# A change to a kernel

A Trainium2 kernel in Tile. Each change is traced through the code before it is run; then its result is given, and at the end why.

## The inputs

From the reference program:

~~~python
D_MODEL = 1024
BATCH = 1
SEQ = 512
DEPTH = 2
GRID_W = 64
CTX_LEN = 256
A_WIDTH = 512
B_WIDTH = 512
A_CONV = 3
B_CONV = 31
AB_IN = 3 * A_WIDTH + 2 * B_WIDTH
AB_OUT = A_WIDTH + B_WIDTH
N_HEADS = 16
N_KV_HEADS = 4
HEAD_DIM = 64
Q_GROUP = N_HEADS // N_KV_HEADS
Q_W = N_HEADS * HEAD_DIM
KV_W = N_KV_HEADS * HEAD_DIM
WINDOW = 128
BLOCK = 128
ROPE_THETA = 10000.0
D_FF = 2816
FFN_CONV = 3
EPS = 1e-6
NEG_INF = -1e30
N_EVEN = (DEPTH + 1) // 2
N_ODD = DEPTH // 2
kernel_name = 'hybrid_conv_swa_diffusion_block'
_drawn_inputs = setup_inputs
def setup_inputs(seed: int = 0) -> dict:
    key = jax.random.key(seed)
    ks = jax.random.split(key, 22)
    def nrm(k, shape, s):
        return jax.random.normal(k, shape, jnp.float32) * s
    return {
        'x': nrm(ks[0], (BATCH, SEQ, D_MODEL), 1.0),
        'c': nrm(ks[1], (BATCH, D_MODEL), 1.0),
        'ctx': nrm(ks[2], (BATCH, CTX_LEN, D_MODEL), 1.0),
        'c_ctx': nrm(ks[3], (D_MODEL,), 1.0),
        'w_mod': nrm(ks[4], (DEPTH, D_MODEL, 6 * D_MODEL), 0.5 * D_MODEL ** -0.5),
        'b_mod': nrm(ks[5], (DEPTH, 6 * D_MODEL), 0.02),
        'norm_mix': 1.0 + nrm(ks[6], (DEPTH, D_MODEL), 0.02),
        'norm_ffn': 1.0 + nrm(ks[7], (DEPTH, D_MODEL), 0.02),
        'w_in_ab': nrm(ks[8], (N_EVEN, D_MODEL, AB_IN), D_MODEL ** -0.5),
        'conv_a': nrm(ks[9], (N_EVEN, A_CONV, A_WIDTH), A_CONV ** -0.5),
        'conv_b': nrm(ks[10], (N_EVEN, B_CONV, B_WIDTH), B_CONV ** -0.5),
        'conv_b_bias': nrm(ks[11], (N_EVEN, B_WIDTH), 0.02),
        'ln_b_gain': 1.0 + nrm(ks[12], (N_EVEN, B_WIDTH), 0.02),
        'ln_b_bias': nrm(ks[13], (N_EVEN, B_WIDTH), 0.02),
        'w_out_ab': nrm(ks[14], (N_EVEN, AB_OUT, D_MODEL), AB_OUT ** -0.5),
        'w_qkv': nrm(ks[15], (N_ODD, D_MODEL, Q_W + 2 * KV_W), D_MODEL ** -0.5),
        'w_o': nrm(ks[16], (N_ODD, Q_W, D_MODEL), Q_W ** -0.5),
        'sinks': nrm(ks[17], (N_ODD, N_HEADS), 1.0),
        'w_up': nrm(ks[18], (DEPTH, D_MODEL, 2 * D_FF), D_MODEL ** -0.5),
        'w_conv_ffn': nrm(ks[19], (DEPTH, FFN_CONV, 2 * D_FF), FFN_CONV ** -0.5),
        'w_down': nrm(ks[20], (DEPTH, D_FF, D_MODEL), D_FF ** -0.5),
        'final_norm': 1.0 + nrm(ks[21], (D_MODEL,), 0.02),
    }
def setup_inputs(seed=0):
    import zlib
    import numpy as np
    out = dict(_drawn_inputs(seed))
    spreads = {}
    factors = {'ctx': 23.688,
     'norm_mix': 5.568,
     'norm_ffn': 37.984,
     'conv_b_bias': 64.0,
     'ln_b_gain': 200.0,
     'ln_b_bias': 200.0,
     'sinks': 8.0,
     'final_norm': 20.318,
     'c_ctx': 8.0,
     'w_qkv': 8.0,
     'w_o': 8.0}
    for name, (base, spread) in spreads.items():
        noise = np.random.default_rng([zlib.crc32(name.encode()), seed]).standard_normal(out[name].shape)
        drawn = base * np.exp(spread * noise) if base else spread * noise
        out[name] = __import__('jax').numpy.asarray(drawn.astype(out[name].dtype))
    for name, factor in factors.items():
        out[name] = (out[name] * factor).astype(out[name].dtype)
    return out
~~~

## The kernel

This version passes the check below. Parts that the changes do not touch are left out, as marked.

~~~python
from collections import deque
from contextlib import ExitStack, contextmanager, nullcontext
from functools import partial
import numpy as np
import concourse.bacc as bacc
import concourse.bass as bass
import concourse.tile as tile
from concourse import mybir
from concourse.bass_utils import run_bass_kernel_spmd
F32 = mybir.dt.float32
BF16 = mybir.dt.bfloat16
F32R = mybir.dt.float32r
I32 = mybir.dt.int32
AF = mybir.ActivationFunctionType
ALU = mybir.AluOpType
PSUM = bass.MemoryType.PSUM
P = 128
DM = 1024
KT = DM // P
# ... lines 20 to 27 stand in the diff
NH = 16
NKV = 4
NB = 4
EPS = 1e-6
NEG = -1e30
SCALE = HD ** -0.5
LAT = (0, SEQ)
CTXS = (C0, T)
HALVES = [(0, SEQ // 2), (SEQ // 2, SEQ)]
CB_TAPS = 31
# ... lines 38 to 43 stand in the diff
for _name, _w in (
    ("cc", 16), ("bmod", 96), ("nmix", 16), ("nffn", 16), ("fin", 8), ("conva", 12), ("convb", 124),
    ("convbb", 4), ("lng", 4), ("lnb", 4), ("wcf", 264),
):
    PARAMS[_name] = (_n, _n + _w)
    _n += _w
NPAR = _n
class Kern:
    def __init__(self, tc, a, out):
        self.tc, self.nc, self.a, self.out = tc, tc.nc, a, out
    def run(self):
        with ExitStack() as ctx:
            self.pool = lambda name, bufs=1, **k: ctx.enter_context(self.tc.tile_pool(name=name, bufs=bufs, **k))
# ... lines 57 to 60 left out
            self.turn(self.psum(ps, "psa", {"slot": (4, 1024)})["slot"])
            for s in self.slots:
                self.gap(s)
            with self.phase("start") as ph:
                h, sl = self.start(ph)
            with self.phase("mix") as self.ph:
                self.layer0_output(self.layer0_input(h, sl))
            with self.phase("ffn0") as self.ph:
                self.ffn(0, [LAT, CTXS], 6)
            with self.phase("attn") as self.ph:
# ... lines 71 to 76 left out
                core = ExitStack()
                self.core = core.enter_context(self.phase("core", "right"))
                o = self.attention(*heads)
            wide.close()
            self.turn(self.psum(ps, "psd", {"slot": (4, 512)})["slot"] + self.ps["av"] + self.ps["pt"])
            with self.phase("h1") as self.act:
# ... lines 83 to 89 stand in the diff
    def psum(self, stack, name, tiles):
        pool = stack.enter_context(self.tc.tile_pool(name=name, bufs=1, space=PSUM, reuse_waits="tile"))
        return {t: [pool.tile([P, w], F32, name=f"{t}{i}") for i in range(n)] for t, (n, w) in tiles.items()}
    @contextmanager
    def phase(self, name, side="left"):
        with self.tc.tile_pool(name=name, bufs=1, side=side, reuse_waits="tile") as p:
            yield p
    def setup(self):
        nc, a = self.nc, self.a
# ... lines 99 to 105 stand in the diff
        nc.sync.dma_start(self.par, a["par"])
        self.ident = self.cst.tile([P, P], F32, name="ident")
        nc.sync.dma_start(self.ident, a["ident"])
        self.onesm = self.cst.tile([P, P], F32, name="onesm")
        nc.vector.memset(self.onesm, 1.0)
        self.ones2 = self.cst.tile([P, 2], F32, name="ones2")
        nc.vector.memset(self.ones2, 1.0 / DM)
        self.ones2b = self.cst.tile([P, 2], F32, name="ones2b")
        nc.vector.memset(self.ones2b, 2.0 / DM)
        self.mod = self.cst.tile([P, 2, 48, 2], F32, name="mod")
        self.gain = self.cst.tile([P, 4, KT, 2], F32, name="gain")
        self.csil = self.cst.tile([P, KT, 2], F32, name="csil")
        nc.scalar.activation(self.csil, self.p("cc").rearrange("p (k c) -> p k c", c=2), AF.Silu)
    def p(self, name):
        lo, hi = PARAMS[name]
        return self.par[:, lo:hi]
    def turn(self, slots):
        self.slots, self.slot_i = slots, 0
    def taken(self):
        s = self.slot()
        i = self.slot_i % len(self.slots)
        return s, (self.slots[i:] + self.slots[:i])[:-1]
    def slot(self):
        s = self.slots[self.slot_i % len(self.slots)]
        self.slot_i += 1
        return s
    def split(self, src, hi, lo):
        self.act_mark = self.nc.scalar.copy(hi, src)
        self.mark = self.nc.vector.tensor_tensor(lo, src, hi.bitcast(F32), op=ALU.subtract)
    def weights(self, dram, n=1024, into=None):
        raw = self.wts.tile([P, 1024], F32, name="wraw", tag="wraw", bufs=3)
        self.nc.sync.dma_start(raw[:, :n], dram)
        hi, lo = into or (self.wts.tile([P, 1024], F32R, name=t, tag=t, bufs=3) for t in ("whi", "wlo"))
        self.split(raw[:, :n], hi[:, :n], lo[:, :n])
        return hi, lo
    def spare(self, i, n=1024, tags=("whi", "wlo")):
        return [self.ph.tile([P, n], F32R, name=t, tag=f"{t}{i}") for t in tags]
    def mm3(self, out, w, k, xh, xl, first, last, more=False):
        hi, lo = (t[:, k * P:(k + 1) * P] for t in w)
        mm = partial(self.nc.tensor.matmul, skip_group_check=more)
        mm(out, lo, xh, start=first, stop=False)
        mm(out, hi, xl, start=False, stop=False)
        self.product = mm(out, hi, xh, start=False, stop=last)
    def gemm(self, out, w, rhs, lo, hi, ks=None, ends=None):
        first, last = ends or (0, len(rhs) - 1)
# ... lines 151 to 153 left out
    def wide_gemm(self, slot, w, rhs, segs, ks=None, ends=None):
        for lo, hi in segs:
            self.gemm(slot[:, lo:hi], w, rhs, lo, hi, ks, ends)
# ... lines 157 to 203 left out
            w = pool.tile([P, DM], F32, name="wmod", tag=tag, bufs=1)
# ... lines 205 to 214 left out
        self.todo.extend(partial(row, j) for j in range(j0, j0 + n))
# ... lines 216 to 222 left out
    def new_ss(self):
        self.ss = self.tmp.tile([P, DM], F32, name="ss", tag="ss", bufs=1)
    def square_in(self, k, lo, hi, sq=None):
# ... lines 226 to 229 left out
        if sq is None:
            sq = self.tmp.tile([P, T], F32, name="sq", tag="tA")[:, :hi - lo]
        nc.scalar.activation(sq, self.x[k][:, lo:hi], AF.Square)
        nc.vector.tensor_tensor(self.ss[:, lo:hi], self.ss[:, lo:hi], sq, op=ALU.add)
    def inverse(self, ss, chunks, ones2, comp, eng):
        nc = self.nc
        n = len(chunks)
        for i, c in enumerate(chunks):
            self.stats = nc.tensor.matmul(comp[:, 2 * i:2 * i + 2], ss[:, c:c + P], ones2, start=True, stop=True)
        v, y, t = (self.tmp.tile([P, 6], F32, name=g, tag=g)[:, :n] for g in ("rv", "ry", "rt"))
        means = comp[:, :2 * n].rearrange("p (n c) -> p n c", c=2)[:, :, 0:1].squeeze(2)
        self.means = nc.scalar.activation(v, means, AF.Copy, bias=EPS)
        eng.tensor_scalar(y.bitcast(I32), v.bitcast(I32), -0.5, float(0x5F3759DF), op0=ALU.mult, op1=ALU.add)
        for _ in range(3):
            eng.tensor_tensor(t, y, y, op=ALU.mult)
            eng.tensor_tensor(t, t, v, op=ALU.mult)
            eng.tensor_scalar(t, t, -0.5, 1.5, op0=ALU.mult, op1=ALU.add)
            eng.tensor_tensor(y, t, y, op=ALU.mult)
        return y
    def rstd(self, ss, segs, ones2, slot, eng=None, pool=None, project=None):
# ... lines 250 to 252 left out
        o = slot
        off = segs[0][0] - segs[0][0] % C0
        y = self.inverse(ss, chunks, ones2, o[:, segs[0][0] - off:segs[0][0] - off + 2 * n], eng or nc.gpsimd)
        d = (pool or self.tmp).tile([P, n, P], F32, name="rd", tag="rd", bufs=1)
# ... lines 257 to 259 left out
        if project:
            with self.tc.issue_after(self.stats.ins):
                next(project)
        i = 0
        with self.tc.issue_after(self.product.ins) if project else nullcontext():
            for lo, hi in segs:
                m = (hi - lo) // P
                nc.tensor.matmul(
# ... lines 268 to 274 stand in the diff
        lo, hi = segs[0][0], segs[-1][1]
        xr = self.tmp.tile([P, T], F32, name="xr", tag="tB")
        nc.vector.tensor_tensor(xr[:, lo:hi], self.x[k][:, lo:hi], r, op=ALU.mult)
        t = self.tmp.tile([P, T], F32, name="ht", tag="tC") if raw is None else raw(k, lo)
        for s0, s1 in segs:
            c = 0 if s0 < SEQ else 1
            if s0 == C0 and len(segs) > 1:
                s0 = SEQ
            gain, add = self.gain[:, n, k, c:c + 1], self.mod[:, l, shift * 8 + k, c:c + 1]
            if k < 2:
                nc.scalar.activation(h[k][0][:, s0:s1], xr[:, s0:s1], AF.Identity, scale=gain, bias=add)
                nc.vector.tensor_scalar(t[:, s0:s1], xr[:, s0:s1], gain, add, op0=ALU.mult, op1=ALU.add)
            else:
                nc.scalar.activation(t[:, s0:s1], xr[:, s0:s1], AF.Identity, scale=gain, bias=add)
        if k < 2:
            nc.vector.tensor_tensor(h[k][1][:, lo:hi], t[:, lo:hi], h[k][0][:, lo:hi].bitcast(F32), op=ALU.subtract)
        else:
            self.split(t[:, lo:hi], h[k][0][:, lo:hi], h[k][1][:, lo:hi])
    def modulated(self, h, r, n, l, shift, seg, raw=None):
        for k in range(KT):
            self.mod_in(h, k, r, n, l, shift, [seg], raw)
    def gate_in(self, k, acc, l, chunk, lo, hi):
        c = 0 if lo < SEQ else 1
        self.nc.vector.scalar_tensor_tensor(
            self.x[k][:, lo:hi], acc, self.mod[:, l, chunk * 8 + k, c:c + 1],
            self.x[k][:, lo:hi], op0=ALU.mult, op1=ALU.add,
        )
    def conv3(self, acc, u, w, n):
        nc = self.nc
        nc.scalar.activation(acc[:, :n], u[:, :n], AF.Copy, scale=w[:, 1:2])
        for o, i, j in ((slice(1, n), slice(0, n - 1), 0), (slice(0, n - 1), slice(1, n), 2)):
            nc.vector.scalar_tensor_tensor(acc[:, o], u[:, i], w[:, j:j + 1], acc[:, o], op0=ALU.mult, op1=ALU.add)
    def project(self, w, n, rhs, segs, l, chunk, ms=range(KT), lead=0, late=0, few=(), room={}):
        def close(m, acc, seg):
            self.gate_in(m, acc, l, chunk, *seg)
            self.square_in(m, *seg)
        nl = len(rhs)
        led = [(m, self.weights(w[m], n), self.places(segs)) for m in ms[:lead]]
        for ks in (range(nl - 1), range(nl - 1, nl)):
            for _, ww, accs in led:
                for acc, seg in zip(accs, segs):
                    self.gemm(acc, ww, rhs, *seg, ks)
        for m, _, accs in led:
# ... lines 318 to 320 left out
        for i, m in enumerate(ms[lead:]):
# ... lines 322 to 324 left out
            now = segs
            if m in ms[len(ms) - late:]:
                held.append((m, ww))
                now = segs[:1]
# ... lines 329 to 332 left out
        for i, (m, ww) in enumerate(held):
            if i in few:
                yield
            with self.tc.issue_after(last.ins):
                acc, = self.places(segs[1:])
# ... lines 338 to 340 left out
    def start(self, ph):
        nc, a = self.nc, self.a
        segs = [LAT, CTXS]
# ... lines 344 to 349 left out
        def piece(q):
            room = lambda _: ph.tile([P, 2, 512], F32, name="wmod", tag="wmod", bufs=14)
# ... lines 352 to 358 left out
        room = [[ph.tile([P, DM], F32R, name=t) for t in ("whi0", "wlo0")], None, None]
        first = [self.weights(a["w_in"][m], into=room[m]) for m in range(3)]
# ... lines 361 to 374 left out
        segs = [LAT, CTXS]
        self.cacc, self.taps, self.last, y = [None] * 4, [], None, [None] * 8
        self.glu(0, sl[0], sl[1])
        self.ahead = self.weights(a["w_in"][3])
# ... lines 379 to 388 left out
    def gates(self):
        def room(quarter):
            return self.ph.tile([P, 2, 512], F32, name="wmod", tag=("whi0", "wlo0")[quarter % 2])
        for i in range(6):
            slot = self.slot()
            yield from self.mod_piece(
                0, 16 + 4 * i, 20 + 4 * i, 0, self.a["wm1"][i], slot[:, 0:P], slot[:, 768:768 + P], room)
    def layer0_output(self, y):
        w, segs = self.a["w_out"], [LAT, CTXS]
# ... lines 398 to 400 left out
        first = [self.weights(w[m][:, half], 4 * P) for m in range(3)]
        with self.tc.issue_after(self.tapped.ins):
            first += [self.weights(w[m][:, half], 4 * P, place(m)) for m in range(3, KT)]
        slots = [self.slot() for _ in range(4)]
        self.turn(slots[1:])
        for s, ww in zip(self.slots[:2], first):
            self.wide_gemm(s, ww, y, segs, range(3), (0, 3))
        self.conv_norm(slots[0], y)
        with self.tc.issue_after(self.mean.ins):
            self.wide_gemm(self.slots[2], first[2], y, segs, range(3), (0, 3))
        for m in range(KT):
            with self.tc.issue_after(self.added.ins if m else self.centred.ins):
                s = self.slot()
                self.wide_gemm(s, first[m], y, segs, range(3 if m < 3 else 0, 4), (0, 3))
                for seg in segs:
                    self.gate_in(m, s[:, seg[0]:seg[1]], 0, 2, *seg)
# ... lines 417 to 419 left out
        room = {m: partial(place, m) for m in range(KT)}
        up = self.a["w_up"][0]
        project = self.project([w[m][:, 4 * P:] for m in range(KT)], 4 * P, y[4:], segs, 0, 2, late=KT, few=(2, 5), room=room)
        self.tokens_in_turn(segs, project, (1, 0, 3), [up[0, 0], up[0, 1], up[1, 0]], 3)
# ... lines 424 to 430 stand in the diff
        room = [None] * (len(rest) - len(room)) + list(room)
        self.pre += [self.weights(w, into=i) for w, i in zip(rest, room)]
        self.modulated(self.h, r, *norm, segs[0], raw)
        self.marks = self.mark, self.act_mark
        self.modulated(self.h, self.spread(segs[1]), *norm, segs[1], raw)
    def spread(self, seg, project=None):
        r = self.tmp.tile([P, SEQ], F32, name="r", tag="r", bufs=1)[:, :seg[1] - seg[0]]
# ... lines 438 to 443 left out
    def tap(self, n):
        for _ in range(n):
            left = [j for j, t in enumerate(self.taps) if t]
# ... lines 447 to 450 left out
            self.taps[self.last].popleft()()
    def do(self, n):
        for _ in range(min(n, len(self.todo))):
            self.todo.popleft()()
    def tile_in(self, m, h, segs):
        w = self.ahead
        if m < 19:
            self.ahead = self.weights(self.a["w_in"][m + 1])
        s = self.slot()
        self.wide_gemm(s, w, h, segs)
        self.tap(9)
        return s
    def glu(self, j, v, g):
        nc = self.nc
        sg = self.tmp.tile([P, T], F32, name="sg", tag="tB")
        sigmoid = nc.scalar.activation(sg, g[:, :T], AF.Sigmoid)
# ... lines 467 to 479 stand in the diff
            self.tapped = nc.vector.scalar_tensor_tensor(
# ... lines 481 to 487 stand in the diff
        w = self.p("conva").rearrange("p (j k) -> p j k", k=3)[:, j, :]
        s = []
        for m in range(3):
            s.append(self.tile_in(8 + 3 * j + m, h, segs))
            if m == 0:
                gc = self.tmp.tile([P, T], F32, name="gc", tag="tB")
                nc.scalar.copy(gc, s[0][:, :T])
            next(gates)
        z = self.tmp.tile([P, T], F32, name="z", tag="tA")
        nc.vector.tensor_tensor(z, s[1][:, :T], gc, op=ALU.mult)
        acc = self.tmp.tile([P, T], F32, name="acca", tag="tC")
        self.conv3(acc, z, w, T)
        ya = self.tmp.tile([P, T], F32, name="ya", tag="tB")
# ... lines 501 to 508 stand in the diff
        nc = self.nc
        segs = [LAT, (SEQ + CB_PAD, CB_N)]
        ones = self.ph.tile([P, P], F32, name="ones")
        nc.vector.memset(ones, 2.0 / DM)
        self.new_ss()
        rs = [self.tmp.tile([P, SEQ], F32, name="r", tag="r", bufs=1), self.ph.tile([P, CTX], F32, name="r")]
        for i, (lo, hi) in enumerate(segs):
            n = hi - lo
            at = slot[:, i * SEQ:][:, :n]
            for j, acc in enumerate((self.cs, *self.cacc[2:])):
                mean = nc.tensor.matmul(at, ones, acc[:, lo:hi], start=j == 0, stop=j == 2)
            ss = self.ss[:, lo - lo % SEQ:][:, :n]
            for j, acc in enumerate(self.cacc):
                centred = nc.vector.tensor_tensor(acc[:, lo:hi], acc[:, lo:hi], at, op=ALU.subtract)
                if j == 0:
                    nc.scalar.activation(ss, acc[:, lo:hi], AF.Square)
                else:
                    sq = self.ph.tile([P, SEQ], F32, name="sqb", tag=("whi0", "wlo0")[j % 2])[:, :n]
                    nc.scalar.activation(sq, acc[:, lo:hi], AF.Square)
                    added = nc.vector.tensor_tensor(ss, ss, sq, op=ALU.add)
            if i == 0:
                self.mean, self.centred, self.added = mean, centred, added
            nc.scalar.copy(rs[i], self.rstd(ss, [(0, n)], self.ones2b, at))
        def finish(j, i):
# ... lines 533 to 539 stand in the diff
            sb = self.tmp.tile([P, SEQ], F32, name="sb", tag="tC")[:, :hi - lo]
            nc.scalar.activation(sb, d, AF.Silu, scale=self.p("lng")[:, j:j + 1], bias=self.p("lnb")[:, j:j + 1])
            self.split(sb, *(t[:, d0:d1] for t in out[4 + j]))
# ... lines 543 to 562 stand in the diff
        q = lambda t, i: t[:, 256 * i:256 * i + 256]
        b = {n: [(q(x[0], i), q(x[1], i)) for x in src] for n, src, i in (
            ("11", h[0::2], 0), ("21", h[1::2], 0), ("22", h[1::2], 1),
            *((n, list(zip(self.th, self.tl)), i) for i, n in enumerate(("n1", "t3", "n2", "t4"))))}
        lo, hi = slice(0, 256), slice(256, 512)
# ... lines 568 to 615 stand in the diff
        whole = segs if l == 0 else [LAT]
        wc = self.p("wcf").rearrange("p (l f k) -> p l f k", l=2, k=3)
        h = self.h
        self.todo = deque()
        conds = 2 - l
        self.cb = self.ph.tile([P, conds, DM], F32, name="cb")
        nc.sync.dma_start(self.cb, a["cc_row"][0:conds].partition_broadcast(P))
        def silu():
            with self.tc.issue_after(self.act_mark.ins):
                nc.scalar.activation(self.cb, self.cb, AF.Silu)
        self.todo.append(silu)
        self.mod_rows(l, 40, 4, conds)
        self.mod_rows(l, 44, 4, conds)
        if l == 0:
            self.mod_rows(1, 0, 16, 2)
            self.todo.append(lambda: self.make_gain(2, 1, 1, self.p("nmix")[:, 8:16], 0, 8))
            self.mod_rows(1, 16, 24, 1)
            self.todo.append(lambda: self.make_gain(3, 1, 4, self.p("nffn")[:, 8:16], 0, 8, 1))
        ups = [(f, part) for f in range(NF) for part in range(2)]
        if l:
            self.quarters()
        self.do(11 if l else 3)
        done = [self.slot() for _ in self.pre]
# ... lines 639 to 662 stand in the diff
                    s = done[i]
                elif l:
                    s = u[part]
                else:
                    w = ahead
                    if i + 1 < len(ups):
                        ahead = self.weights(a["w_up"][l, ups[i + 1][0], ups[i + 1][1]])
# ... lines 670 to 675 stand in the diff
            sg = self.tmp.tile([P, T], F32, name="sgf", tag="tC")
# ... lines 677 to 697 stand in the diff
        i = (GROUPS[-1][0] - 1) % ng
        def cb():
# ... lines 700 to 707 stand in the diff
        if l == 0:
            self.tokens_in_turn(segs, project, (2, 1, 0), [a["w_k"][0], a["w_k"][1], a["w_q"][0]])
        else:
            next(project)
            y = self.inverse(self.ss, range(*segs[0], P), self.ones2, self.slot(), nc.vector)
            with self.tc.issue_after(self.stats.ins):
                next(project)
            next(project)
            with self.tc.issue_after(self.product.ins):
                slots = self.turned(segs[0])
            y1 = self.inverse(self.ss, range(*segs[1], P), self.ones2, self.slot(), nc.vector)
# ... lines 719 to 723 left out
    def rope(self, s, tab):
        nc = self.nc
        q, t, y = (self.tmp.tile([P, T], F32, name="rp", tag=g)[:, :SEQ] for g in ("tA", "tB", "tC"))
# ... lines 727 to 732 left out
        nc.vector.tensor_tensor(y, y, t, op=ALU.add)
        return y
    def qkv(self):
        nc, a = self.nc, self.a
        segs = [LAT, CTXS]
# ... lines 738 to 746 stand in the diff
        sl = [self.slot(), self.slot()]
        self.side_by_side(sl, h, segs)
        kk = []
        for i, s in enumerate(sl):
            y = self.rope(s[:, :SEQ], tab)
            for j in range(2):
                hi, lo = (self.ph.tile([P, SEQ + CTX], F32R, name=f"k{c}{2 * i + j}") for c in "hl")
                r = slice(64 * j, 64 * j + 64)
                for d in (j, 1 - j):
                    rd = slice(64 * d, 64 * d + 64)
                    for o, src in ((slice(0, SEQ), y), (slice(SEQ, SEQ + CTX), s[:, C0:T])):
                        nc.scalar.copy(hi[rd, o], src[r])
                        nc.vector.tensor_tensor(lo[rd, o], src[r], hi[r, o].bitcast(F32), op=ALU.subtract)
                kk.append((hi, lo))
        qs = []
        for i in range(KT):
            s = self.slot()
            self.gemm(s[:, :SEQ], wq[i] if i < 2 else self.weights(a["w_q"][i]), h, *LAT)
            pair = self.ph.tile([P, 2, SEQ], F32R, name="qs", tag=f"qs{i}")
            qs += [pair[:, 0, :], pair[:, 1, :]]
            y = self.rope(s[:, :SEQ], tab)
# ... lines 768 to 772 left out
        with self.tc.issue_after(self.copied.ins):
            nc.scalar.activation(self.tmp.tile([P, 1], F32, name="z", tag="z", bufs=4), self.onesm[:, 0:1], AF.Exp)
        vs = []
        wv = [self.weights(a["w_v"][i]) for i in range(2)]
        ps = []
        mask = self.tmp.tile([P, 512], F32, name="mask", tag="rd", bufs=1)
        nc.sync.dma_start(mask, a["mask"][:, P:])
        for b in range(6):
            c = b * P if b < 4 else C0 + (b - 4) * P
            o = self.slot()[:, 0:256]
            for k in range(KT):
# ... lines 784 to 787 left out
                nc.tensor.matmul(o, xh, hi, start=False, stop=k == KT - 1)
            t = self.ph.tile([P, NKV, HD], F32, name=f"v{b}")
# ... lines 790 to 793 left out
    def attention(self, qs, kk, vs, nsink, ps):
# ... lines 795 to 802 left out
        def ahead(n):
# ... lines 804 to 808 left out
        def project(m, ks=range(KT)):
            s = self.ps["av"][1][:, 256 * (m % 2):256 * (m % 2) + 256]
            if ks[0] == 0:
                with self.tc.issue_after(begun[m + 2][0].ins), self.tc.issue_after(begun[m + 2][1].ins):
                    self.wo = self.weights(a["w_o"][m])
            self.gemm(s, self.wo, o, *HALVES[0], ks)
            if ks[-1] == KT - 1:
                self.gate_in(m, s, 1, 2, *HALVES[0])
                self.square_in(m, *HALVES[0], self.tmp.tile([P, 256], F32, name="sq", tag="rd", bufs=1))
        for i, (b, kv) in enumerate(its):
            blocks = self.blocks(b)
            pt = []
            for step in range(len(blocks)):
                ahead(4 * i + 6 + min(step, 3))
                pt.append(self.transposed(step, ps[4 * i:4 * i + 4]))
# ... lines 824 to 829 left out
            begun.append(self.scored)
            av = self.av(i)
            for gg in range(2):
                oh, ol = o[2 * kv + gg]
                self.split(av[:, gg * P:(gg + 1) * P], oh[:, b * P:(b + 1) * P], ol[:, b * P:(b + 1) * P])
# ... lines 835 to 841 left out
    def scores(self, i, b, kv, g, qs, kk, mask, nsink, s):
# ... lines 843 to 847 left out
        mk = mask[:, mask.shape[1] - n:] if b == 0 else mask[:, 0:n]
        q = qs[hd][:, b * P:(b + 1) * P]
        for lo, hi, c0 in ((SEQ - nl, SEQ, kb[0] * P), (SEQ, SEQ + CTX, SEQ)):
            for part in (1, 0):
                nc.tensor.matmul(s[:, lo:hi], q, kk[kv][part][:, c0:c0 + hi - lo], start=part == 1, stop=part == 0)
# ... lines 853 to 860 stand in the diff
        self.scored = scored, nc.scalar.activation(sm[:, :n + 1], sm[:, :n + 1], AF.Exp, scale=-1.0, bias=nm, accum_out=z)
        nc.vector.reciprocal(z, z)
        nc.vector.tensor_scalar(sm[:, :n], sm[:, :n], z, None, op0=ALU.mult)
        return sm
    def transposed(self, i, ps):
# ... lines 866 to 869 left out
        pool, tag = ((self.core, "pt0"), (self.core, "pt1"), (self.tmp, "r"))[i % 3]
        t = pool.tile([P, 512], F32, name="pt", tag=tag, bufs=1)
# ... lines 872 to 879 left out
    def output(self, o):
        a = self.a
        w = a["w_up"][1]
        room = [[self.act.tile([P, DM], F32R, name=f"{t}{i}") for t in ("whi", "wlo")] for i in range(3)]
        self.raw = [self.act.tile([P, 1024], F32, name="raw", tag=f"th{p}") for p in range(KT // 2)]
        def raw(k, lo):
            t = self.raw[k // 2]
            if k % 2 == 0:
                return t[:, 0:512]
            return t[:, 768:1024] if lo == 0 else t[:, 256:768]
# ... lines 890 to 896 stand in the diff
        for p, raw in enumerate(self.raw):
            b = raw.rearrange("p (q n) -> p q n", q=4)
            t, u = (self.tmp.tile([P, T], F32, name="qs", tag=g)[:, :SEQ] for g in ("tA", "tB"))
            nc.vector.tensor_tensor(
                t.rearrange("p (q n) -> p q n", q=2), b[:, 0:3:2, :], b[:, 1:2, :].broadcast_to([P, 2, 256]), op=ALU.subtract)
# ... lines 902 to 904 left out
            for i, src in enumerate((t, u)):
                self.split(src, hi[:, 512 * i:512 * i + 512], lo[:, 512 * i:512 * i + 512])
            self.th.append(hi)
            self.tl.append(lo)
    def turned(self, seg):
        nc = self.nc
        for k in range(KT):
# ... lines 912 to 914 left out
        for half in range(2):
            for c in range(*seg, P):
                slots.append(self.slot())
# ... lines 918 to 920 left out
    def final(self, seg, slots, y, both=True):
        nc = self.nc
        for i, s in enumerate(slots):
            half, c = divmod(i, 2)
            tag, bufs = (("tC", 2), ("tC", 2), ("r", 1), ("rd", 1))[i] if both else (("tA", "tB")[c], 2)
            o = self.tmp.tile([P, 512], F32, name="fo", tag=tag, bufs=bufs)
# ... lines 927 to 932 left out
def _rope_tables():
    rows = SEQ // GRID_W
    row = np.repeat(np.arange(rows), GRID_W).astype(np.float32)
    col = np.tile(np.arange(GRID_W), rows).astype(np.float32)
    nf = HD // 4
    inv = np.float32(10000.0) ** (-np.arange(nf, dtype=np.float32) / np.float32(nf))
# ... lines 939 to 948 left out
def _tiles(w):
    k, m = w.shape
    return np.ascontiguousarray(w.reshape(k // P, P, m // P, P).transpose(2, 1, 0, 3)).reshape(m // P, P, k)
def _cols(v, n):
    v = np.asarray(v)
    return np.moveaxis(v.reshape(*v.shape[:-1], n, P), -1, 0)
def _pack(i):
    d = {}
    x = np.zeros((P, KT, T), np.float32)
    x[:, :, 0:SEQ] = i["x"][0].T.reshape(KT, P, SEQ).transpose(1, 0, 2)
    x[:, :, C0:T] = i["ctx"][0].T.reshape(KT, P, CTX).transpose(1, 0, 2)
# ... lines 960 to 962 left out
    par = {
        "cc": cc.reshape(2, KT, P).transpose(2, 1, 0),
# ... lines 965 to 970 left out
    d["par"] = np.concatenate([np.ascontiguousarray(par[n]).reshape(P, -1) for n in PARAMS], axis=1)
# ... lines 972 to 975 left out
    piece = lambda c: np.ascontiguousarray(wm[0][:, c].reshape(4, 2, P, 512).transpose(0, 2, 1, 3))
# ... lines 977 to 979 left out
    d["wmt"] = np.ascontiguousarray(wm.transpose(0, 2, 1)).reshape(2, 48, P, DM)
# ... lines 981 to 987 left out
    d["w_out"] = _tiles(i["w_out_ab"][0])
    wq, wk, wv = np.split(i["w_qkv"][0], [DM, DM + 256], axis=1)
    d["w_q"], d["w_k"] = _tiles(wq), _tiles(wk)
    d["w_v"] = np.ascontiguousarray(wv.reshape(2, 4, P, 256).transpose(0, 2, 1, 3)).reshape(2, P, 1024)
# ... lines 992 to 999 stand in the diff
def kernel(**inputs):
    arrays = _pack({n: np.asarray(v) for n, v in inputs.items()})
    nc = bacc.Bacc("TRN2", target_bir_lowering=False, num_devices=1, dynamic_dma_scratch_size=1024)
    a = {
        n: nc.dram_tensor(f"in_{n}", v.shape, mybir.dt.from_np(v.dtype), kind="ExternalInput").ap()
        for n, v in arrays.items()
    }
    a["w_down"] = [[a[f"w_down{n}"][l] for n in range(len(GROUPS))] for l in range(2)]
    out = nc.dram_tensor("out_x", (SEQ, DM), F32, kind="ExternalOutput").ap()
# ... lines 1009 to 1012 left out
    return got.reshape(1, SEQ, DM)
~~~

## The check

Each version is built for the chip and then run in the instruction-level simulator with its race detector on. The run must end, and the outputs must be finite and agree with the reference within bounds. A version can fail by a data race, a semaphore race, a deadlock, NaN or inf, wrong values, a read of memory that it has not written, or a refusal by the build. The simulator fills memory that was never written with NaN and refuses most reads of bytes that still belong to an earlier tile. Tile gives a tile its slot at its first write; tiles of one tag take their slots in the order in which the code first writes them, while other ready work may be reordered; a deadlock over slots is found when the kernel is built.

## Change 1, to the kernel above

~~~diff
--- before.py
+++ after.py
@@ -20,8 +20,9 @@
 SEQ = 512
 CTX = 256
 GRID_W = 64
-C0 = SEQ + 2
+C0 = SEQ + 8
 T = C0 + CTX
+TW = 896
 FF = 2816
 NF = FF // P
 HD = 64
@@ -38,6 +39,11 @@
 CB_PAD = 15
 CB_W = CB_PAD + SEQ + CB_PAD + CTX + CB_PAD
 CB_N = SEQ + CB_PAD + CTX
+FEW = 3
+DOWNS = {
+    **{4 * grp + 4 + i: [(grp, 2 * i), (grp, 2 * i + 1)] for grp in range(3) for i in range(4)},
+    17: [(3, 0), (3, 1), (3, 2)], 18: [(3, 3), (3, 4), (3, 5)], 19: [(3, 6), (3, 7)],
+}
 GROUPS = [list(range(i, j)) for i, j in ((0, 4), (4, 8), (8, 12), (12, 17), (17, 22))]
 PARAMS = {}
 _n = 0
@@ -83,7 +89,7 @@
                 self.output(o)
                 core.close()
                 with self.phase("ffn1", "right") as self.ph:
-                    self.ffn(1, HALVES, 6)
+                    self.ffn(1, HALVES, 8)
             ps.close()
     def gap(self, slot):
         self.nc.vector.memset(slot[:, SEQ:C0], 0.0)
@@ -99,7 +105,8 @@
         self.cst = self.pool("cst")
         self.wts = self.pool("wts")
         self.tmp = self.pool("tmp", 2)
-        self.par = self.cst.tile([P, NPAR], F32, name="par")
+        self.dram = self.pool("dram", space=bass.MemoryType.DRAM)
+        self.par = self.cst.tile([P, NPAR + 64], F32, name="par")[:, :NPAR]
         self.x = [self.cst.tile([P, T], F32, name=f"x{k}") for k in range(KT)]
         for k in range(KT):
             nc.sync.dma_start(self.x[k], a["x"][:, k, :])
@@ -268,7 +275,7 @@
                     o[:, lo - off:hi - off], self.onesm, d[:, i:i + m, :].rearrange("p n c -> p (n c)"), start=True, stop=True)
                 i += m
         return o[:, segs[0][0] - off:segs[-1][1] - off]
-    def new_h(self, n=T):
+    def new_h(self, n=TW):
         return [tuple(self.act.tile([P, n], F32R, name="h", tag=f"h{c}{k}") for c in "hl") for k in range(KT)]
     def mod_in(self, h, k, r, n, l, shift, segs, raw=None):
         nc = self.nc
@@ -424,7 +431,7 @@
     def tokens_in_turn(self, segs, project, norm, first, early=1, room=(), raw=None):
         self.pre = [self.weights(w) for w in first[:early]]
         next(project)
-        self.h = self.new_h(segs[-1][1])
+        self.h = self.new_h(-(-segs[-1][1] // P) * P)
         r = self.spread(segs[0], project)
         next(project)
         rest = first[early:]
@@ -467,13 +474,13 @@
         if j == 3:
             with self.tc.issue_after(sigmoid.ins):
                 nc.scalar.activation(self.tmp.tile([P, 1], F32, name="z", tag="z", bufs=4), self.ones2[:, 0:1], AF.Silu)
-        ub = self.ph.tile([P, CB_W], F32, name="ub", tag=f"gh{4 + j}")
+        ub = self.ph.tile([P, TW], F32, name="ub", tag=f"gh{4 + j}")[:, :CB_W]
         for lo, n in ((0, CB_PAD), (CB_PAD + SEQ, CB_PAD), (CB_W - CB_PAD, CB_PAD)):
             nc.gpsimd.memset(ub[:, lo:lo + n], 0.0)
         for dst, (lo, hi) in ((CB_PAD, LAT), (2 * CB_PAD + SEQ, CTXS)):
             nc.vector.tensor_tensor(ub[:, dst:dst + hi - lo], v[:, lo:hi], sg[:, lo:hi], op=ALU.mult)
         w = self.p("convb").rearrange("p (j k) -> p j k", k=CB_TAPS)[:, j, :]
-        acc = self.ph.tile([P, CB_W], F32, name="cacc", tag=f"gl{4 + j}")[:, :CB_N]
+        acc = self.ph.tile([P, TW], F32, name="cacc", tag=f"gl{4 + j}")[:, :CB_N]
         self.cacc[j] = acc
         nc.scalar.activation(acc, ub[:, :CB_N], AF.Identity, scale=w[:, 0:1], bias=self.p("convbb")[:, j:j + 1])
         def tap(t):
@@ -481,7 +488,7 @@
                 acc, ub[:, t:t + CB_N], w[:, t:t + 1], acc, op0=ALU.mult, op1=ALU.add)
         self.taps.append(deque(partial(tap, t) for t in range(1, CB_TAPS)))
         if j == 1:
-            self.cs = self.ph.tile([P, CB_N], F32, name="cs", tag="cs")
+            self.cs = self.ph.tile([P, TW], F32, name="cs", tag="cs")[:, :CB_N]
             self.taps[1].append(lambda: nc.gpsimd.tensor_tensor(self.cs, self.cacc[0], acc, op=ALU.add))
     def conva(self, j, h, segs, gates):
         nc = self.nc
@@ -501,8 +508,12 @@
         nc.vector.tensor_tensor(ya, s[2][:, :T], acc, op=ALU.mult)
         return self.pair(j, ya, T, T)
     def pair(self, j, src, n, width):
-        gh = self.ph.tile([P, width], F32R, name="gh", tag=f"gh{j}")
-        gl = self.ph.tile([P, width], F32R, name="gl", tag=f"gl{j}")
+        if j > 5 and width == SEQ:
+            t = self.ph.tile([P, 2, SEQ], F32R, name="gp", tag=("cb", "wmod")[j - 6])
+            self.split(src[:, :n], t[:, 0, :], t[:, 1, :])
+            return t[:, 0, :], t[:, 1, :]
+        gh = self.ph.tile([P, -(-width // P) * P], F32R, name="gh", tag=f"gh{j}")
+        gl = self.ph.tile([P, -(-width // P) * P], F32R, name="gl", tag=f"gl{j}")
         self.split(src[:, :n], gh[:, :n], gl[:, :n])
         return gh, gl
     def conv_norm(self, slot, out):
@@ -533,7 +544,7 @@
             (lo, hi), (d0, d1) = segs[i], (LAT, CTXS)[i]
             if i == 0:
                 out[4 + j] = tuple(
-                    self.ph.tile([P, T], F32R, name=t, tag=tag)
+                    self.ph.tile([P, TW], F32R, name=t, tag=tag)
                     for t, tag in (("gh", f"gh{4 + j}"), ("gl", ("gl8", "cs", "whi0", "wlo0")[j])))
             d = self.tmp.tile([P, SEQ], F32, name="dn", tag="tB")[:, :hi - lo]
             nc.vector.tensor_tensor(d, self.cacc[j][:, lo:hi], rs[i], op=ALU.mult)
@@ -543,20 +554,63 @@
         for i in range(2):
             for j in range(4):
                 finish(j, i)
+    def weight_sums(self):
+        dma = self.nc.gpsimd.dma_start
+        w = self.a["w_up"][1]
+        add = dict(accum_op=ALU.add)
+        self.sums = {}
+        def pair(f):
+            a11, a21, a12, a22 = (w[f, i, :, j:j + 512] for i, j in ((0, 0), (0, 512), (1, 0), (1, 512)))
+            s1, s3 = (self.dram.tile([P, 512], F32, name=t, tag=f"{t}_{f}") for t in ("s1", "s3"))
+            s24 = self.dram.tile([P, 1024], F32, name="s24", tag=f"s24_{f}")
+            s2, s4 = s24[:, 0:512], s24[:, 512:1024]
+            self.sums[f] = s1, s24, s3
+            dma(s1, a21)
+            dma(s3, a11)
+            yield
+            dma(s1, a22, **add)
+            dma(s3, a21, **add)
+            yield
+            dma(s2, s1)
+            yield
+            dma(s2, a11, **add)
+            yield
+            dma(s4, s2)
+            yield
+            dma(s4, a12, **add)
+        under = []
+        todo = deque(range(FEW, NF))
+        while todo or under:
+            if todo:
+                under.append(pair(todo.popleft()))
+            under = [b for b in under if next(b, self) is None]
+            yield
     def load_seven(self, f):
-        nc = self.nc
         w = self.a["w_up"][1][f]
-        ra, rb, rc = (self.wts.tile([P, 1024], F32, name="wraw", tag="wraw", bufs=3) for _ in range(3))
-        rd = self.ph.tile([P, 512], F32, name="wrd", tag="wrd")
-        nc.sync.dma_start(ra, w[0])
-        nc.sync.dma_start(rd, w[1][:, 512:])
-        nc.sync.dma_start(rc[:, 512:], w[1][:, :512])
-        nc.vector.tensor_tensor(rc[:, :512], ra[:, :512], ra[:, 512:], op=ALU.add)
-        nc.vector.tensor_tensor(ra[:, 512:], ra[:, 512:], rd, op=ALU.add)
-        nc.vector.tensor_tensor(rb[:, :512], ra[:, 512:], ra[:, :512], op=ALU.add)
-        nc.vector.tensor_tensor(rb[:, 512:], rb[:, :512], rc[:, 512:], op=ALU.add)
-        return ra, rb, rc, rd
-    def seven(self, f, parts, h, then):
+        s1, s24, s3 = self.sums[f]
+        for parts in ((w[0][:, :512], s1), (s24,), (s3, w[1][:, :512]), (w[1][:, 512:],)):
+            raw, n = self.wts.tile([P, 1024], F32, name="wraw", tag="wraw", bufs=3), 0
+            for p in parts:
+                self.nc.sync.dma_start(raw[:, n:n + p.shape[1]], p)
+                n += p.shape[1]
+            yield raw[:, :n]
+    def next_seven(self, raws, out, first=False):
+        for i, raw in enumerate(raws):
+            if i == 0 and first:
+                for j in range(2):
+                    hi, lo = (self.ph.tile([P, SEQ], F32R, name=t, tag=f"{t}{4 + j}") for t in ("gh", "gl"))
+                    self.split(raw[:, 512 * j:512 * j + 512], hi, lo)
+                    out.append((hi, lo))
+            else:
+                if i == 3:
+                    hi, lo = (self.act.tile([P, DM], F32R, name=f"{t}2") for t in ("whi", "wlo"))
+                else:
+                    hi, lo = (self.wts.tile([P, 1024], F32R, name=t, tag=t, bufs=3) for t in ("whi", "wlo"))
+                n = raw.shape[1]
+                self.split(raw, hi[:, :n], lo[:, :n])
+                out.extend((hi[:, j:j + 512], lo[:, j:j + 512]) for j in range(0, n, 512))
+            yield
+    def seven(self, f, parts, h, then, early, late):
         nc = self.nc
         xa, va, ya = (self.slot()[:, :256] for _ in range(3))
         ua, ug = (self.ph.tile([P, SEQ], F32, name=n, tag=f"{n}{f % 2}") for n in ("ua", "ug"))
@@ -568,48 +622,32 @@
         def product(acc, w, n, start=False):
             for k in range(4):
                 self.mm3(acc, w, k, *b[n][k], start and k == 0, k == 3, not start)
-        (a11, s1), (s2, s4), (s3, a12), (a22,) = parts
+        a11, s1, s2, s4, s3, a12, a22 = parts
         product(xa, a11, "11", True)
         nc.scalar.copy(ua[:, lo], xa)
         product(va, s1, "n1", True)
         nc.scalar.activation(ug[:, hi], va, AF.Copy, scale=-1.0)
-        then(0)
+        then()
+        early()
         product(xa, s2, "n2")
         nc.scalar.copy(ua[:, hi], xa)
         product(va, s4, "22")
-        then(1)
+        nc.vector.tensor_tensor(ua[:, hi], ua[:, hi], va, op=ALU.add)
+        then()
+        product(ya, a12, "21", True)
+        nc.vector.tensor_tensor(ua[:, lo], ua[:, lo], ya, op=ALU.add)
         product(xa, s3, "t3")
         nc.vector.tensor_tensor(ug[:, hi], ug[:, hi], xa, op=ALU.subtract)
-        product(ya, a12, "21", True)
-        then(2)
+        then()
+        late()
         product(xa, a22, "t4")
-        then(3)
-        nc.vector.tensor_tensor(ua[:, hi], ua[:, hi], va, op=ALU.add)
-        nc.vector.tensor_tensor(ua[:, lo], ua[:, lo], ya, op=ALU.add)
         nc.scalar.activation(ug[:, lo], xa, AF.Copy, scale=-1.0)
+        then()
         return ua, ug
-    def late(self, i):
+    def late_room(self, i):
         return [self.act.tile([P, DM], F32R, name=f"{t}{i}") for t in ("whi", "wlo")]
     def quarter_room(self, p):
         return [pool.tile([P, 1024], F32R, name=t, tag=f"{t}{p}") for t, pool in (("th", self.act), ("tl", self.ph))]
-    def halves(self, hi, lo):
-        return (hi[:, :512], lo[:, :512]), (hi[:, 512:], lo[:, 512:])
-    def split_seven(self, raws, i, first=False):
-        raw = raws[i]
-        if first:
-            out = []
-            for j in range(2):
-                hi, lo = (self.ph.tile([P, SEQ], F32R, name=t, tag=f"{t}{4 + j}") for t in ("gh", "gl"))
-                self.split(raw[:, 512 * j:512 * j + 512], hi, lo)
-                out.append((hi, lo))
-            return out
-        if i == 3:
-            hi, lo = (self.act.tile([P, DM], F32R, name=f"{t}2")[:, :512] for t in ("whi", "wlo"))
-            self.split(raw, hi, lo)
-            return [(hi, lo)]
-        hi, lo = (self.wts.tile([P, 1024], F32R, name=t, tag=t, bufs=3) for t in ("whi", "wlo"))
-        self.split(raw, hi, lo)
-        return self.halves(hi, lo)
     def ffn(self, l, segs, ng):
         nc, a = self.nc, self.a
         n = segs[-1][1]
@@ -639,24 +677,27 @@
         self.side_by_side(done, h, segs)
         nf = len(done)
         if l == 0:
+            sums = self.weight_sums()
             with self.tc.issue_after(self.marks[0].ins), self.tc.issue_after(self.marks[1].ins):
                 ahead = self.weights(a["w_up"][l, ups[nf][0], ups[nf][1]], into=self.spare(0))
         else:
-            raws = self.load_seven(nf // 2)
-            self.parts = [self.split_seven(raws, i, i == 0) for i in range(4)]
+            ahead = []
+            for _ in self.next_seven(self.load_seven(FEW), ahead, True):
+                pass
         g = []
         def up(f):
-            nonlocal ahead, raws
+            nonlocal ahead
             acc = []
-            if l and 2 * f >= nf:
-                now = self.parts
-                if f + 1 < NF:
-                    raws = self.load_seven(f + 1)
-                    self.parts = []
-                def then(i):
-                    if f + 1 < NF:
-                        self.parts.append(self.split_seven(raws, i))
-                u = self.seven(f, now, h, then)
+            if l and f >= FEW:
+                now, ahead = ahead, []
+                then = self.next_seven(self.load_seven(f + 1), ahead) if f + 1 < NF else iter(())
+                head = deque(partial(down, *t) for t in DOWNS.get(f, ()))
+                fresh = any(f == grp[0] for grp in GROUPS)
+                early = lambda: [head.popleft()() for _ in range(0 if fresh else len(head) // 2)]
+                late = lambda: head and head.popleft()()
+                u = self.seven(f, now, h, lambda: next(then, None), early, late)
+                for t in head:
+                    t()
             for part in range(2):
                 i = 2 * f + part
                 if i < nf:
@@ -670,6 +711,7 @@
                     s = self.slot()
                     self.wide_gemm(s, w, h, whole)
                     self.do(1)
+                    next(sums, None)
                 t = self.tmp.tile([P, T], F32, name="cf", tag=("tA", "tB")[part])
                 self.conv3(t, s, wc[:, l, 22 * part + f, :], n)
                 acc.append(t)
@@ -677,21 +719,21 @@
             nc.scalar.activation(sg[:, :n], acc[1][:, :n], AF.Silu)
             nc.vector.tensor_tensor(sg[:, :n], sg[:, :n], acc[0][:, :n], op=ALU.mult)
             g.append(self.pair(f % ng, sg, n, n))
-        def down(grp):
-            for m in range(KT):
-                room = (self.spare(m % 3) if m % 3 < 2 else None) if l == 0 else self.late(m % 2)
-                w = self.weights(a["w_down"][l][grp][m], len(GROUPS[grp]) * P, room)
-                s = self.slot()
-                self.wide_gemm(s, w, g[GROUPS[grp][0]:GROUPS[grp][-1] + 1], whole)
-                for lo, hi in whole:
-                    self.gate_in(m, s[:, lo:hi], l, 5, lo, hi)
-                if grp < 2:
-                    self.do(1)
+        def down(grp, m):
+            room = (self.spare(m % 3) if m % 3 < 2 else None) if l == 0 else self.late_room(m % 2)
+            w = self.weights(a["w_down"][l][grp][m], len(GROUPS[grp]) * P, room)
+            s = self.slot()
+            self.wide_gemm(s, w, [g[f] for f in GROUPS[grp]], whole)
+            for lo, hi in whole:
+                self.gate_in(m, s[:, lo:hi], l, 5, lo, hi)
+            if grp < 2:
+                self.do(1)
         for grp, fs in enumerate(GROUPS):
             for f in fs:
                 up(f)
-                if grp and f == fs[0]:
-                    down(grp - 1)
+                if l == 0 and grp and f == fs[0]:
+                    for m in range(KT):
+                        down(grp - 1, m)
         self.do(len(self.todo))
         self.new_ss()
         wd, last = a["w_down"][l][-1], g[GROUPS[-1][0]:]
@@ -700,8 +742,7 @@
             t = self.ph.tile([P, 2, DM], F32R, name="wcb", tag="cb")
             return t[:, 0, :], t[:, 1, :]
         if l == 0:
-            room = {4: partial(self.spare, 0), 5: partial(self.spare, 1), 7: cb}
-            room[6] = partial(self.spare, i, n, ("gh", "gl"))
+            room = {4: partial(self.spare, 0), 5: partial(self.spare, 1), 7: cb, 6: partial(self.spare, i, TW, ("gh", "gl"))}
         else:
             room = {4 + p: partial(self.quarter_room, p) for p in range(4)}
         project = self.project(wd, len(last) * P, last, segs, l, 5, lead=2, late=6, few=(2, 4), room=room)
@@ -738,9 +779,9 @@
         h = self.h
         tab = self.ph.tile([P, 2, SEQ], F32, name="tab")
         nc.sync.dma_start(tab, a["rope"])
-        sink = self.ph.tile([P, NH], F32, name="sink")
+        sink = self.ph.tile([P, P], F32, name="sink")[:, :NH]
         nc.sync.dma_start(sink, a["sinks"].partition_broadcast(P))
-        nsink = self.ph.tile([P, NH], F32, name="nsink")
+        nsink = self.ph.tile([P, P], F32, name="nsink")[:, :NH]
         nc.vector.tensor_scalar(nsink, sink, -1.0, None, op0=ALU.mult)
         wq = [self.pre[2], self.weights(a["w_q"][1], into=[
             self.ph.tile([P, DM], F32R, name="wq", tag=f"qs{i}") for i in (KT - 2, KT - 1)])]
@@ -853,8 +894,8 @@
         if i % 10 < 6:
             sm = self.tmp.tile([P, T], F32, name="sm", tag=("tA", "tB", "tC")[i % 10 % 3])
         else:
-            sm = self.core.tile([P, 642], F32, name="sm", tag=f"sm{i % 10}")
-        nm, z = (self.tmp.tile([P, 1], F32, name=t, tag=t, bufs=4) for t in ("nm", "z"))
+            sm = self.core.tile([P, 768], F32, name="sm", tag=f"sm{i % 10}")
+        nm, z = (self.tmp.tile([P, w], F32, name=t, tag=t, bufs=4)[:, :1] for t, w in (("nm", 32), ("z", 1)))
         scored = nc.vector.tensor_tensor_reduce(
             sm[:, :n], s[:, SEQ - nl:SEQ + CTX], mk, -SCALE, nsink[:, hd:hd + 1], ALU.add, ALU.min, nm)
         nc.gpsimd.tensor_copy(sm[:, n:n + 1], nsink[:, hd:hd + 1])
@@ -890,7 +931,6 @@
         half = self.project(a["w_o"], DM, o, HALVES[1:], 1, 2, few=(1, 3))
         self.tokens_in_turn(
             HALVES, half, (3, 1, 3), [w[f, part] for f in range(3) for part in range(2)], 0, room, raw)
-        self.room = room
     def quarters(self):
         nc = self.nc
         self.th, self.tl = [], []
@@ -992,8 +1032,8 @@
     wo = i["w_o"][0].reshape(4, 2, 2, HD, DM).transpose(0, 2, 1, 3, 4).reshape(DM, DM)
     d["w_o"] = _tiles(wo)
     d["w_up"] = np.stack([_tiles(i["w_up"][l]).reshape(2, NF, P, DM).transpose(1, 0, 2, 3) for l in range(2)])
-    even_odd = d["w_up"][1, 3:].reshape(NF - 3, 2, P, KT // 2, 2, P).transpose(0, 4, 2, 1, 3, 5)
-    d["w_up"][1, 3:] = even_odd.reshape(NF - 3, 2, P, DM)
+    even_odd = d["w_up"][1, FEW:].reshape(NF - FEW, 2, P, KT // 2, 2, P).transpose(0, 4, 2, 1, 3, 5)
+    d["w_up"][1, FEW:] = even_odd.reshape(NF - FEW, 2, P, DM)
     for n, fs in enumerate(GROUPS):
         d[f"w_down{n}"] = np.stack([_tiles(i["w_down"][l][fs[0] * P:(fs[-1] + 1) * P]) for l in range(2)])
     return {n: np.ascontiguousarray(v) for n, v in d.items()}
~~~

### Trace

**Step 1. Inventory.**
- Constants: `C0` 514→520, `T` 770→776; new `TW = 896`, `FEW`, `DOWNS`. These touch every latent/context column index.
- `self.ffn(1, HALVES, 8)`: eight `g` pairs in turn instead of six.
- `setup`: a DRAM pool; `par` is a slice of a padded tile.
- `new_h`, `tokens_in_turn`, `ub`, `cacc`, `cs`, `conv_norm`, `pair`: widths rounded up. `pair` also puts j = 6, 7 in tags `cb` and `wmod`.
- `weight_sums`: Pool-queue DMAs, some accumulating, into DRAM tiles `s1`, `s24`, `s3`.
- `load_seven`, `next_seven`, `seven`: operand sums come from DRAM; the product order changes; `early`/`late` hooks are added.
- `ffn`: `down(grp, m)` is spread over `up(f)`; `room[6]` has width `TW`.
- `qkv`, `scores`: padded small tiles, `sm` 768 and `nm` 32 wide. `output` loses `self.room`. `_pack` uses `FEW` for 3.

**Step 2. The gap of 8 columns.** Does an index assume 514? `gap` clears `slot[:, SEQ:C0]`, now 512..519, and `T` = 776 fits a 1024-wide slot. `mod_in` starts its context segment at `SEQ` when there are two segments, so the `h` gap is written. `_pack` zeroes `x` over all `T` columns. `conv_norm` overwrites 512..767 in its slot, which covered the old gap as well as the new one, and `self.turn(slots[1:])` drops that slot. The hidden lines about re-clearing cannot be checked; every printed use is symbolic. The pieces at `slot[:, 768:768 + P]` sit beyond the gap.

**Step 3. Widths.** `CB_W` = 15+512+15+256+15 = 813 and `CB_N` = 783, both below 896. `pair` at width 776 gives ceil(776/128)·128 = 896, and `spare(i, TW, ("gh","gl"))` asks for the same 896 under `gh4` (i = 16 % 6 = 4); it receives 5·128 = 640 columns. `sm` needs at most 640+1 columns of 768. `new_h` with a segment end of 512 gives 512. Padding columns are never sliced by printed readers: they use `:T`, `:CB_N`, `:NH`, `:1`. The complete SBUF total cannot be formed, since pool lines are left out. Growth is about 504 B per `h` tile, 8 KiB over sixteen; in ffn1 the 2 KiB `wrd` tag disappears.

**Step 4. `weight_sums` trips.** `todo` holds f = 3..21, 19 pairs. Each `next(sums)` appends one pair and advances all. A pair has five yields and therefore needs six advances; the sixth returns, `next(b, self)` gives `self`, and the pair is removed. The last pair is appended on call 19 and finishes on call 24. Layer 0 has 44 ups; `tokens_in_turn` was given three first tiles, so nf = 3 and the calling branch runs 41 times. All sums are therefore issued before `ffn(1, ...)`.

**Step 5. Algebra.** Old code: s3 = a11+a21, s1 = a21+a22, s2 = s1+a11, s4 = s2+a12. New: `dma(s1, a21)` then `+a22`; `dma(s3, a11)` then `+a21`; `dma(s2, s1)` then `+a11`; `dma(s4, s2)` then `+a12`. They are equal, in the same order of addition. The `w[f, i, :, j:j + 512]` indices agree with the permutation of `w_up[1, FEW:]`.

**Step 6. Ordering of those DMAs.** Could an accumulate overtake the copy it adds to? Queue order would not prevent it: the Trainium skill says two DMAs on one engine are not ordered and an accumulate beside another access loses updates, so a completion wait is needed. Destinations here are `self.dram.tile` objects, and Tile derives RAW, WAR and WAW waits from tile accesses; `s2`/`s4` are slices of one tracked tile. The sync-queue load in `load_seven` reads the same tiles and gets a RAW wait. Each pair makes DRAM tiles of its own, which keeps the pairs apart. Accumulation is issued from GpSimd, the one engine that may issue it, and all operands are fp32, so no cast occurs.

**Step 7. Descriptor scratch.** `dynamic_dma_scratch_size=1024` is small. One such plain copy is 128 rows of 2 KiB, roughly 9 descriptors a side per engine over 16 engines. Rings span 16 partitions, 1024 B each, or 1024 16-byte descriptors a side. One DMA fits by that reading; how the builder measures it is not printed, so some risk stays.

**Step 8. `next_seven` and `seven`.** For f = 3, `first` puts a11, s1 in `gh4`, `gh5`; then (s2, s4) and (s3, a12) take two `wts` slots, and a22 takes `whi2`/`wlo2`. The list order matches `a11, s1, s2, s4, s3, a12, a22 = parts`. Four `then()` calls fetch four pieces: after s1 (frees pair 0), after s4 (pair 1), after s3 (both a12 and s3 consumed), and after a22. Each new `whi` claim thus follows in code the last matmul of the slot it needs; at f = 3 the first takes the third, free slot. `gh4` is rewritten by `pair` only at f = 4. At f = 21 `iter(())` ends quietly. No cycle arises over the three `wraw` slots either, as each split waits only on earlier products.

**Step 9. PSUM in `seven`.** `xa` stays open from a11 to a22 while `early`/`late` take slots. At most one early and one late down occur inside (f = 18: 3//2 = 1), so indices k..k+4 are taken. The turn holds four `psd` slots plus `av` (at least two, by `self.ps["av"][1]`) plus `pt`, so k+5 ≥ the wrap and `xa` is not hit. `ya` moved earlier: it starts with `start=True` in its own bank, and `ua[:, lo]` was already copied from `xa`. `ua[:, hi] += va` reads `va` after s4. The values are unchanged.

**Step 10. `DOWNS` against `g` reuse (f % 8).** Groups 0, 1, 2 go at f = 4..7, 8..11, 12..15, two per trip, covering m = 0..7. Group 0 reads slots 0..3, rewritten by `pair` at the end of f = 8, after the downs of f = 7. Group 1 reads 4..7, rewritten from f = 12, after f = 11. Group 2 reads 0..3, rewritten from f = 16. Group 3 (f = 12..16; slots 4, 5, 6, 7, 0) is read at f = 17..19, while those trips write 1, 2, 3; f = 20 writes 4. The first read at f = 4 needs `g[3]`, appended in `up(3)`. Group 4 goes to `project`.

**Step 11. Tags `cb`, `wmod`.** Is `self.cb` still needed at f = 6? With l = 1 the list holds silu plus eight rows printed, and `self.do(11)` runs before the first `up`, with down's `self.do(1)` also at f = 4, 5. There would be a later reader only if work remained; the hidden lines of `mod_rows` cannot be seen. Sizes fit: [P, 1, 1024] against [P, 2, 512]. The layer-0 `cb` closure lives in another phase. `late_room` uses `whi0/1`, leaving `whi2` to a22.

**Step 12. Weighing.** No fault follows from the printed lines. The riskiest new access is the chain of accumulating DMAs on `s24`, closed by `self.dram.tile` making it tracked. What remains is space and the small scratch, neither of which can be totalled. The forecast is that the version will pass.

Verdict before the run: it passes the check (chance of passing: 76 in 100).

### Result

The version passed the check.

## Why change 1 passed

A near version produced NaN or inf:

~~~text
NonfiniteError: s24_6707 has 65536 nan elements, 50%
~~~

From that version to this one:

~~~diff
--- before.py
+++ after.py
@@ -560,12 +560,10 @@
         add = dict(accum_op=ALU.add)
         self.sums = {}
-        def batch(f0, f1):
-            n = f1 - f0
-            a11, a21, a12, a22 = (w[f0:f1, i, :, j:j + 512] for i, j in ((0, 0), (0, 512), (1, 0), (1, 512)))
-            s1, s3 = (self.dram.tile([n, P, 512], F32, name=t, tag=f"{t}_{f0}") for t in ("s1", "s3"))
-            s24 = self.dram.tile([n, P, 1024], F32, name="s24", tag=f"s24_{f0}")
-            s2, s4 = s24[:, :, 0:512], s24[:, :, 512:1024]
-            for f in range(f0, f1):
-                self.sums[f] = s1[f - f0], s24[f - f0], s3[f - f0]
+        def pair(f):
+            a11, a21, a12, a22 = (w[f, i, :, j:j + 512] for i, j in ((0, 0), (0, 512), (1, 0), (1, 512)))
+            s1, s3 = (self.dram.tile([P, 512], F32, name=t, tag=f"{t}_{f}") for t in ("s1", "s3"))
+            s24 = self.dram.tile([P, 1024], F32, name="s24", tag=f"s24_{f}")
+            s2, s4 = s24[:, 0:512], s24[:, 512:1024]
+            self.sums[f] = s1, s24, s3
             dma(s1, a21)
             dma(s3, a11)
@@ -585,6 +583,5 @@
         while todo or under:
             if todo:
-                f = todo.popleft()
-                under.append(batch(f, f + 1))
+                under.append(pair(todo.popleft()))
             under = [b for b in under if next(b, self) is None]
             yield
@@ -715,6 +712,5 @@
                     self.wide_gemm(s, w, h, whole)
                     self.do(1)
-                    if part:
-                        next(sums, None)
+                    next(sums, None)
                 t = self.tmp.tile([P, T], F32, name="cf", tag=("tA", "tB")[part])
                 self.conv3(t, s, wc[:, l, 22 * part + f, :], n)
~~~

The sums are issued only as far as layer 0 drives the generator. `deque(range(FEW, NF))` holds 19 pairs. Each `next` starts one pair and advances every open one. A pair has five yields, so it needs six advances, and the pair of f = 21, started on call 19, ends on call 24. The branch with `next(sums, None)` runs for i = 3 to 43, which is 41 calls.

The near version put that line under `if part:`, leaving only odd i: 21 calls. Its pair for f = 20 then got four advances and f = 21 got three: `s2` written, `dma(s4, s2)` never issued. `s4` is half of `s24`, 128 × 512 = 65536 of 131072 elements, exactly the 50% in the message. The tile is likely f = 20, which layer 1 loads first; the message does not say. f = 19 would also lack `a12`, finite but wrong. The change from `batch` to `pair` leaves the stages alike.

The rule, counting advances against calls, comes from the code; NaN in never-written memory comes from the stated check.

On a chip. No chip run of this version is shown, and a pass in the simulator leaves that open.

The trace in hindsight. The forecast was right. Step 4 decided it: six advances, finish on call 24, 41 calls; all three recount correctly, though step 12 named the accumulate order as the riskiest access instead of this count.

Step 8 is false in "`gh4` is rewritten by `pair` only at f = 4": with f % 8 it is rewritten at f = 4, 12 and 20. Its conclusion stands, since f = 4 is the first.

Step 9 is false in "k+5 ≥ the wrap", which is the wrong way round: four `psd` slots and at least two `av` slots put the first reuse of the `xa` slot at k+6 or later. Its conclusion stands, since only k to k+4 are taken while `xa` is open.

The pass settles, for this check, the space and descriptor-scratch doubts of steps 3 and 7. Step 7 rested on a guess about how the builder measures the ring. Steps 2, 3 and 11 leaned in part on left-out lines.

To carry over. When work is issued by a generator that another loop advances, count the advances the last item needs and the calls the loop really makes, including any condition around the `next`.
